# A change to a kernel

A Trainium2 kernel in Tile. Each change is traced through the code before it is run; then its result is given, and at the end why.

## The inputs

From the reference program:

~~~python
D_MODEL = 1024
BATCH = 1
SEQ = 256
DEPTH = 2
N_EVEN = (DEPTH + 1) // 2
N_ODD = DEPTH // 2
EPS = 1e-6
GM_GROUPS = 4
GM_CH = D_MODEL // 8
GM_WIDTH = GM_GROUPS * GM_CH
GM_CHUNK = 128
POOL_WINDOWS = (2, 4, 8, 16)
POOL_GROUPS = len(POOL_WINDOWS)
POOL_CH = D_MODEL // 8
POOL_WIDTH = POOL_GROUPS * POOL_CH
POOL_MAXW = max(POOL_WINDOWS)
EVEN_IN = 2 * GM_WIDTH + POOL_WIDTH
EVEN_MIX = GM_WIDTH + POOL_WIDTH
DA_HEADS = D_MODEL // 128
DA_QK_DIM = 64
DA_V_DIM = 2 * DA_QK_DIM
DA_Q_WIDTH = DA_HEADS * 2 * DA_QK_DIM
DA_V_WIDTH = DA_HEADS * DA_V_DIM
ODD_IN = 2 * DA_Q_WIDTH + DA_V_WIDTH
Q_BLOCK = 128
ROPE_THETA = 10000.0
PEER_HEADS = 8
PEER_NKEYS = 128
PEER_EXPERTS = PEER_NKEYS * PEER_NKEYS
PEER_QDIM = 256
PEER_HALF = PEER_QDIM // 2
PEER_TOPK = 16
PEER_TOKEN_BLOCK = 128
kernel_name = "hybrid_gmlp_pool_diffattn_peer_adaln"
~~~

The reference program's inputs, by name, type and shape:

~~~text
x: float32 [1, 256, 1024]
c: float32 [1, 1024]
positions: int32 [1, 256]
ada_w: float32 [2, 1024, 6144]
ada_b: float32 [2, 6144]
norm_mix: float32 [2, 1024]
norm_ffn: float32 [2, 1024]
ev_w_in: float32 [1, 1024, 1536]
ev_g_v: float32 [1, 512]
ev_w_s: float32 [1, 4, 128, 128]
ev_b_s: float32 [1, 4, 128]
ev_w_pool: float32 [1, 4, 128, 128]
ev_pool_scale: float32 [1, 512]
ev_w_out: float32 [1, 1024, 1024]
od_w_in: float32 [1, 1024, 3072]
od_lam_q1: float32 [1, 64]
od_lam_k1: float32 [1, 64]
od_lam_q2: float32 [1, 64]
od_lam_k2: float32 [1, 64]
od_g_sub: float32 [1, 128]
od_w_out: float32 [1, 1024, 1024]
peer_w_q: float32 [2, 1024, 8, 256]
peer_sub_keys: float32 [2, 8, 2, 128, 128]
peer_u: float32 [2, 16384, 1024]
peer_v: float32 [2, 16384, 1024]
final_norm: float32 [1024]
~~~

## The kernel

This version passes the check below. Parts that the changes do not touch are left out, as marked.

~~~python
import math
from contextlib import ExitStack
import numpy as np
import concourse.bass as bass
import concourse.tile as tile
from concourse import mybir
from concourse._compat import with_exitstack
F32 = mybir.dt.float32
F32R = mybir.dt.float32r
F16 = mybir.dt.float16
I32 = mybir.dt.int32
U32 = mybir.dt.uint32
AF = mybir.ActivationFunctionType
OP = mybir.AluOpType
AX = mybir.AxisListType
P = 128
D = 1024
S = 256
NCH = 8
EPS = 1e-6
HEADS = 8
NKEYS = 128
TOPK = 16
WINDOWS = (2, 4, 8, 16)
ROW = [TOPK // (a + 1) for a in range(TOPK)]
OFF = [sum(ROW[:a]) for a in range(TOPK)]
NCAND = sum(ROW)
NEG = -3.0e38
LAM_INIT = 0.8 - 0.6 * math.exp(-0.3 * 1)
NA = 64
NB = 36
NT = NKEYS - NA - NB
V_ADAB, V_NMIX, V_NFFN, V_FIN, V_GV, V_PS, V_GS, NV = 0, 96, 112, 128, 136, 140, 144, 145
# ... lines 34 to 39 stand in the diff
    nc = tc.nc
    PS = bass.MemoryType.PSUM
    const = ctx.enter_context(tc.tile_pool(name="const", bufs=1))
    raws = ctx.enter_context(tc.tile_pool(name="raws", bufs=4))
    hls = ctx.enter_context(tc.tile_pool(name="hls", bufs=3))
    mm_ps = ctx.enter_context(tc.tile_pool(name="mm_ps", bufs=2, space=PS))
    aux_ps = ctx.enter_context(tc.tile_pool(name="aux_ps", bufs=2, space=PS))
    acc_ps = ctx.enter_context(tc.tile_pool(name="acc_ps", bufs=1, space=PS))
    dram = ctx.enter_context(tc.tile_pool(name="dram", bufs=1, space=bass.MemoryType.DRAM))
    ctx.enter_context(tc.manual_schedule())
    dma = nc.sync.dma_start
    def mm(out_, l, r, start, stop):
        nc.tensor.matmul(out_, l, r, start=start, stop=stop, skip_group_check=True)
# ... lines 53 to 59 stand in the diff
    ident = const.tile([P, P], F32, name="ident")
# ... lines 61 to 66 stand in the diff
                   allow_small_or_imprecise_dtypes=True)
    nc.vector.tensor_scalar(ident, ident, 0.0, None, op0=OP.is_equal)
    nc.vector.memset(ones, 1.0)
    iotar = const.tile([P, P, GT], F16, name="iotar")
    nc.vector.tensor_copy(iotar, iota[:, :, None].to_broadcast([P, P, GT]))
    tabs = const.tile([P, 2, TOPK], F16, name="tabs")
# ... lines 73 to 80 stand in the diff
            self.jobs = []
            self.credit = 0.0
        def add(self, gen):
            self.jobs.append(gen)
        def run(self, budget):
            self.credit += budget
            while self.jobs and self.credit > 0:
                try:
                    self.credit -= next(self.jobs[0])
                except StopIteration:
                    self.jobs.pop(0)
            if not self.jobs:
                self.credit = 0.0
        def flush(self):
            for g in self.jobs:
                for _ in g:
                    pass
            self.jobs = []
            self.credit = 0.0
    side = Side()
    experts = ([("u", i) for i in range(NA + NB)] + [("v", i) for i in range(NT)] +
               [("u", i) for i in range(NA + NB, NKEYS)] + [("v", i) for i in range(NT, NKEYS)])
    stream = []
    for l in range(2):
        stream += [((ev_in, od_in)[l], j) for j in range((12, 24)[l])]
# ... lines 106 to 121 stand in the diff
        lof = lo.rearrange("p a b -> p (a b)")
        nc.scalar.copy(hif, r)
        m = P * head["pool"]
        if m:
            nc.gpsimd.tensor_tensor(lof[:, :m], r[:, :m], hif[:, :m].bitcast(F32), op=OP.subtract)
        if m < D:
# ... lines 128 to 147 stand in the diff
            i = 1 + 3 * m
            if a <= 8 * i and 8 * i + 8 <= b:
                g0 = (V_NMIX, V_NFFN)[m] + 8 * l
                nc.vector.scalar_tensor_tensor(scl[:, l, m, :], mod[l][:, 8 * i:8 * i + 8], 1.0,
# ... lines 152 to 169 stand in the diff
        j = (2 + 3 * m) * 8 + n
        return mod[l][:, j:j + 1]
    class Norm:
        def __init__(self, buf):
            self.buf, self.ss, self.sq, self.n = buf, aux(), [], 0
        def square(self, c):
            q = self.buf(c)
            nc.scalar.activation(q, xt[:, c, :], AF.Square)
            self.sq.append(q)
        def sums(self):
            for q in self.sq:
                mm(self.ss[:, :S], ones, q, self.n == 0, self.n == NCH - 1)
                self.n += 1
            self.sq = []
        def rstd(self, work):
            self.sums()
            r = work.tile([P, S], F32, name="rstd", bufs=1)
            nc.scalar.activation(r, self.ss[:, :S], AF.Sqrt, bias=epst, scale=1.0 / D)
            nc.vector.reciprocal(r, r)
# ... lines 189 to 225 stand in the diff
        cnt_t = work.tile([P, 4, S], F32, name="cnt")
        nc.gpsimd.dma_start(wst, ws)
        nc.gpsimd.dma_start(wpt, wpool)
        nc.gpsimd.dma_start(bsb, bs.to_broadcast([P, 4 * P]).rearrange("p (a b) -> p a b", a=4))
        nc.gpsimd.dma_start(cnt_t, cnt.to_broadcast([P, 4 * S]).rearrange("p (a b) -> p a b", a=4))
        for g in range(4):
            nc.gpsimd.affine_select(wst[:, g, :], wst[:, g, :], pattern=[[1, P]], compare_op=OP.is_ge,
                                    fill=0.0, base=0, channel_multiplier=-1)
        pad = work.tile([P, 4, 16 + S], F32, name="pad")
        nc.gpsimd.memset(pad[:, :, :16], 0.0)
        pd = [work.tile([P, 4, 16 + S], F32, name=f"pd{i}") for i in range(2)]
        for t in pd:
            nc.gpsimd.memset(t[:, :, :16], 0.0)
# ... lines 239 to 254 stand in the diff
                for g in range(4):
                    nc.tensor.transpose(pt[:, g * P:(g + 1) * P], zv[:, g, t * P:(t + 1) * P], ident)
                st = work.tile([P, 6], F32, name="st", bufs=2)
                mv = work.tile([P, 4], F32, name="mv", bufs=2)
                nc.vector.bn_stats(st, pt)
                nc.vector.bn_aggr(mv[:, :2], st)
                nc.scalar.activation(mv[:, 2:3], mv[:, 1:2], AF.Sqrt, bias=epst, scale=1.0)
                nc.vector.reciprocal(mv[:, 3:4], mv[:, 2:3])
                nc.vector.tensor_scalar(vn[:, t, :], pt, mv[:, 0:1], mv[:, 3:4], op0=OP.subtract,
                                        op1=OP.mult)
        def pool_sums():
            cur = pad
            for g, w in enumerate(WINDOWS):
# ... lines 268 to 270 left out
                t = work.tile([P, S], F32, name="pl", bufs=4)
                nc.vector.tensor_mul(t, nxt[:, g, 16:], cnt_t[:, g, :])
                nc.vector.tensor_sub(t, t, pad[:, g, 16:])
                pooled.append(t)
                cur = nxt
        pooled = []
        def pool_mix(g):
# ... lines 278 to 285 stand in the diff
            for n in range(2):
                mm(ps[:, n * P:(n + 1) * P], vn[:, n, g * P:(g + 1) * P], wst[:, g, :], True, True)
            sv = work.tile([P, S], F32, name="sv", bufs=4)
            nc.vector.scalar_tensor_tensor(sv.rearrange("p (a b) -> p a b", a=2),
                                           ps[:, :S].rearrange("p (a b) -> p a b", a=2),
                                           vec[:, V_GV + g:V_GV + g + 1],
# ... lines 292 to 300 stand in the diff
            elif j < 8:
                nc.scalar.copy(pad[:, g, 16:], ps)
            else:
# ... lines 304 to 311 stand in the diff
                gating(0)
                gating(1)
            if j == 7:
                gating(2)
                gating(3)
                pool_sums()
            if j in (9, 10):
# ... lines 319 to 369 stand in the diff
        nc.gpsimd.affine_select(msk, msk, pattern=[[-1, P]], compare_op=OP.is_ge, fill=-1.0e30,
# ... lines 371 to 378 stand in the diff
            m2 = work.tile([P, 2, S], F32, name="m2", bufs=2)
            nc.vector.tensor_mul(qk, pair, cs[:, None, :].to_broadcast([P, 2, S]))
            for q in range(4):
                a, b = slice(32 * q, 32 * q + 32), slice(32 * (q ^ 1), 32 * (q ^ 1) + 32)
                nc.vector.tensor_mul(m2[a], pair[b], sn[a, None, :].to_broadcast([32, 2, S]))
            nc.gpsimd.tensor_add(qk, qk, m2)
            qks[h] = qk
        def scores(h):
            qk = qks.pop(h)
            for m in range(2):
                rows = slice(64 * m, 64 * m + 64)
                for t in range(2):
                    kv = P * (t + 1)
                    mm(acc[2 * (h % 2) + m][:, P * t:P * t + kv], qk[rows, 0, t * P:(t + 1) * P],
                       qk[rows, 1, :kv], True, True)
        def softmax(h):
            ps, zs = [], []
            for m in range(2):
                a = acc[2 * (h % 2) + m]
                dg = a[:, :512].rearrange("p (a b) -> p a b", a=2)[:, :, :P]
                nc.vector.tensor_add(dg, dg, msk[:, None, :].to_broadcast([P, 2, P]))
                mx = work.tile([P, 2], F32, name="mx", bufs=4)
                nc.vector.tensor_reduce(mx[:, 0:1], a[:, :P], axis=AX.X, op=OP.max)
                nc.vector.tensor_reduce(mx[:, 1:2], a[:, P:384], axis=AX.X, op=OP.max)
                nc.vector.tensor_scalar(mx, mx, -0.125, None, op0=OP.mult)
                p = work.tile([P, 384], F32, name="pr", bufs=6)
                z = work.tile([P, 2], F32, name="z", bufs=6)
                nc.scalar.activation(p[:, :P], a[:, :P], AF.Exp, bias=mx[:, 0:1], scale=0.125,
                                     accum_out=z[:, 0:1])
                nc.scalar.activation(p[:, P:], a[:, P:384], AF.Exp, bias=mx[:, 1:2], scale=0.125,
                                     accum_out=z[:, 1:2])
                ps.append(p)
                zs.append(z)
            avs[h] = (ps, zs)
        def combine(h):
# ... lines 414 to 416 left out
            nc.vector.tensor_scalar(z1, z1, neg_lam, None, op0=OP.mult)
            for t, sl in ((0, slice(0, P)), (1, slice(P, 384))):
                nc.vector.tensor_scalar(p1[:, sl], p1[:, sl], z1[:, t:t + 1], None, op0=OP.mult)
                nc.vector.scalar_tensor_tensor(p0[:, sl], p0[:, sl], z0[:, t:t + 1], p1[:, sl],
                                               op0=OP.mult, op1=OP.add)
        def turn(h):
            (p0, _), _ = avs.pop(h)
# ... lines 424 to 426 left out
            nc.scalar.copy(at[:, h], pt[:, :384].rearrange("p (a b) -> p a b", a=3))
        def v_turn(b):
            v = vTs.pop(b)
# ... lines 430 to 435 left out
        def o_of(b):
            po = acc[b]
            for h in (2 * b, 2 * b + 1):
                for t in range(2):
                    dst = po[:, (h % 2) * S + t * P:(h % 2) * S + (t + 1) * P]
                    for k in range(t + 1):
                        mm(dst, at[:, h, t + k, :], vt[:, k, h * P:(h + 1) * P], k == 0, k == t)
            for h in (2 * b, 2 * b + 1):
                for t in range(2):
                    src = po[:, (h % 2) * S + t * P:(h % 2) * S + (t + 1) * P]
                    sq = work.tile([P, P], F32, name="osq", bufs=2)
                    nc.scalar.activation(sq, src, AF.Square, accum_out=oss[:, h, t:t + 1])
        def o_norm(b):
            hs = slice(2 * b, 2 * b + 2)
            nc.scalar.activation(oss[:, hs], oss[:, hs], AF.Sqrt, bias=epst, scale=1.0 / P)
            nc.vector.reciprocal(oss[:, hs], oss[:, hs])
            ons[b] = work.tile([P, 2, 2, P], F32, name="on", bufs=2)
            for k in range(2):
                for t in range(2):
                    src = acc[b][:, k * S + t * P:k * S + (t + 1) * P]
                    nc.vector.tensor_scalar(ons[b][:, k, t, :], src, oss[:, 2 * b + k, t:t + 1], None, op0=OP.mult)
        ons = {}
        def o_turn(b):
            on = ons.pop(b)
            pt = aux()
            for k in range(2):
                for t in range(2):
# ... lines 463 to 470 stand in the diff
        def at_step(j, f, a):
            plan.setdefault(j, []).append((f, a))
        for h in range(HEADS):
# ... lines 474 to 486 stand in the diff
                v = work.tile([P, 2, S], F32, name="vT", bufs=2)
                nc.scalar.copy(v, pair)
# ... lines 489 to 506 stand in the diff
        store = gb[:, :16, :].rearrange("p a b -> p (a b)").rearrange("p (t h n) -> p t h n", t=2, h=16)
        iT = work.tile([P, 2, S], F16, name="iT")
        gp = work.tile([P, 2, S], F16, name="gp")
        def q_scores(j, q):
            sp = aux()
            for k in range(2):
                for t in range(2):
                    mm(sp[:, (2 * t + k) * P:(2 * t + k + 1) * P], q[:, k, t * P:(t + 1) * P],
                       skt[:, j - 1 + k, :], True, True)
            nc.scalar.copy(store[:, :, j - 1:j + 1, :], sp.rearrange("p (t k n) -> p t k n", t=2, k=2))
        scratch = gb[:, 16:, :].rearrange("p a b -> p (a b)")
        cursor = [0]
        def temp(shape):
            n = int(np.prod(shape))
            ap = scratch[:, cursor[0]:cursor[0] + n]
            cursor[0] += n
            assert cursor[0] <= (NB - 16) * S
# ... lines 524 to 528 left out
        def top16(group):
            for vals, idx, src in group:
                nc.vector.max(vals[:, 0:8], src)
            for vals, idx, src in group:
                nc.vector.max_index(idx[:, 0:8], vals[:, 0:8], src)
            for vals, idx, src in group:
                nc.vector.match_replace(src, vals[:, 0:8], src, NEG)
            for vals, idx, src in group:
                nc.vector.max(vals[:, 8:16], src)
            for vals, idx, src in group:
                nc.vector.max_index(idx[:, 8:16], vals[:, 8:16], src)
        def topk_job():
            for t in range(2):
                cursor[0] = 0
                sv = temp((16, TOPK))
                si = temp((16, TOPK))
                sih = temp((16, TOPK // 2)).bitcast(F16).rearrange("p (h q) k -> p h q k", q=2)
                cand = temp((HEADS, NCAND))
                fv = temp((HEADS, TOPK))
                fi = temp((HEADS, TOPK))
                sm = temp((HEADS,))
                sel = temp((HEADS, TOPK, TOPK // 2)).bitcast(F16)
                siu = si.bitcast(U32)
                fiu = fi.bitcast(U32)
                for hp in range(0, 16, 2):
                    top16([(sv[:, k, :], siu[:, k, :], store[:, t, k, :]) for k in (hp, hp + 1)])
                    yield 1500
                nc.vector.tensor_copy(sih, siu.rearrange("p (h q) k -> p h q k", q=2))
                svh = sv.rearrange("p (h q) k -> p h q k", q=2)
                for a in range(8):
                    nc.vector.tensor_add(cand[:, :, OFF[a]:OFF[a] + ROW[a]],
                                         svh[:, :, 0, a:a + 1].to_broadcast([P, HEADS, ROW[a]]),
# ... lines 561 to 584 left out
                look(d1[:, :, None, :].to_broadcast(shp), res[:, 0])
                yield 3600
                nc.scalar.activation(gt, gt, AF.Exp)
                b_f = temp((HEADS, TOPK))
                look(tabs[:, 1, None, None, :].to_broadcast(shp), b_f)
                nc.vector.tensor_sub(b_f, pos_f, b_f)
                yield 3800
                nc.vector.tensor_tensor(sel, b_f[:, :, :, None].to_broadcast(shp),
                                        iota[:, None, None, :TOPK].to_broadcast(shp), op=OP.is_equal)
                yield 2300
                look(sih[:, :, 1, None, :].to_broadcast(shp), res[:, 1])
                nc.vector.tensor_reduce(sm, gt, axis=AX.X, op=OP.add)
                nc.vector.reciprocal(sm, sm)
                nc.vector.tensor_mul(gt, gt, sm[:, :, None].to_broadcast([P, HEADS, TOPK]))
                yield 7000
                pt = aux()
                for k, a in enumerate((res[:, 0], res[:, 1], gt)):
                    nc.tensor.transpose(pt[:, k * P:(k + 1) * P], a.rearrange("p a b -> p (a b)"), ident)
                ts = slice(t * P, (t + 1) * P)
                nc.scalar.copy(iT[:, :, ts], pt[:, :2 * P].rearrange("p (a b) -> p a b", a=2))
                nc.scalar.activation(gp[:, 0, ts], pt[:, 2 * P:3 * P], AF.Copy, scale=GSCALE)
                yield 2600
                nc.vector.scalar_tensor_tensor(gp[:, 1, ts], pt[:, 2 * P:3 * P], GSCALE, gp[:, 0, ts],
                                               op0=OP.mult, op1=OP.subtract)
                yield 300
        def g_job(lo_i, n, parts):
            prev = None
            for t0 in list(range(0, S, GT)) + [None]:
                cur = None
                if t0 is not None:
                    ts = slice(t0, t0 + GT)
                    oa = work.tile([P, P, GT], F16, name="oa", bufs=2)
                    oe = work.tile([P, n, GT], F16, name="oe", bufs=1)
                    ob = work.tile([P, 2, n, GT], F16, name="ob", bufs=2)
                    nc.vector.tensor_tensor(oa, iotar, iT[:, None, 0, ts].to_broadcast([P, P, GT]), op=OP.is_equal)
                    nc.vector.tensor_tensor(oe, iotar[:, lo_i:lo_i + n, :],
                                            iT[:, None, 1, ts].to_broadcast([P, n, GT]), op=OP.is_equal)
                    nc.vector.tensor_mul(ob, oe[:, None, :, :].to_broadcast([P, 2, n, GT]),
                                         gp[:, :, None, ts].to_broadcast([P, 2, n, GT]))
                    cur = (t0, oa, ob)
                if prev is not None:
                    p0, oa, ob = prev
                    g = aux().rearrange("p (t i) -> p t i", t=GT)
                    for k in range(GT):
                        for q in range(2):
                            mm(g[:, k, :n], oa[:, :, k], ob[:, q, :, k], q == 0, q == 1)
# ... lines 631 to 635 left out
                prev = cur
                yield 2450
        def rows2(i):
            if i < NA:
                return ga[:, i:i + 2, :]
# ... lines 641 to 661 stand in the diff
                return
            ch = work.tile([P, 2, S], F32R, name="ch", bufs=2)
            cl = work.tile([P, 2, S], F32R, name="cl", bufs=2)
            src = rows2(i)
            nc.scalar.copy(ch, src)
            nc.vector.tensor_tensor(cl, src, ch.bitcast(F32), op=OP.subtract)
            csp[i] = (ch, cl)
        def v_mm(i, w, c):
            ch, cl = csp[i - i % 2]
            dst = acc[c // 2][:, (c % 2) * S:(c % 2 + 1) * S]
            for n, (a, b) in enumerate(((w[0], ch), (w[0], cl), (w[1], ch))):
                mm(dst, a[:, c, :], b[:, i % 2, :], i == 0 and n == 0 and c % 2 == 0, i == NKEYS - 1 and n == 2)
        for kind, i in experts:
            head["pool"] = 8 if side.jobs and not (kind == "v" and i >= NA) else 2
            if kind == "u":
                if i == NA:
                    side.flush()
# ... lines 679 to 687 stand in the diff
                if i == NKEYS - 1:
                    side.add(g_job(NA, NB + NT, [(gb[:, :, :], NB), (ga[:, :NT, :], NT)]))
                continue
# ... lines 691 to 698 stand in the diff
                    csplit(i + 2)
            if i < NKEYS - 3:
                w = take()
                for c in range(NCH):
                    v_mm(i, w, c)
                if i % 2:
# ... lines 705 to 710 stand in the diff
            for c in (2 * b, 2 * b + 1):
                for k in range(3):
                    v_mm(NKEYS - 3 + k, ws[k], c)
            norm.sums()
            for c in (2 * b, 2 * b + 1):
                nc.vector.scalar_tensor_tensor(xt[:, c, :], acc[b][:, (c % 2) * S:(c % 2 + 1) * S],
                                               gate_of(l, 1, c), xt[:, c, :], op0=OP.mult, op1=OP.add)
                norm.square(c)
        return norm
    norm = None
    for l in range(2):
# ... lines 722 to 728 stand in the diff
            ga = gpool.tile([P, NA, S], F32, name="ga")
            gb = gpool.tile([P, NB, S], F32, name="gb")
            norm = peer(l, ga, gb, work)
    with ExitStack() as es:
        work = es.enter_context(tc.tile_pool(name="fin", bufs=1))
        r = norm.rstd(work)
        for c in range(NCH):
            o = work.tile([P, S], F32, name="o", bufs=8)
            nc.vector.scalar_tensor_tensor(o, xt[:, c, :], vec[:, V_FIN + c:V_FIN + c + 1], r,
                                           op0=OP.mult, op1=OP.mult)
            (dma if c % 2 else nc.scalar.dma_start)(out[:, c, :], o)
def _chunks(v):
    v = np.asarray(v)
    return v.reshape(-1, P).T
def _blocks(w):
    k, n = w.shape
    a = w.reshape(NCH, P, n // 256, 2, P)
    return np.ascontiguousarray(a.transpose(2, 1, 3, 0, 4)).reshape(n // 256, P, 2 * D)
def _layout(i):
    f = lambda k: np.asarray(i[k])
    x = f("x")[0]
    a = {}
    a["xT"] = x.T.reshape(NCH, P, S).transpose(1, 0, 2)
    a["crow"] = f("c").reshape(1, D)
    a["vecs"] = np.concatenate([_chunks(f("ada_b")), _chunks(f("norm_mix")), _chunks(f("norm_ffn")),
                                _chunks(f("final_norm")), _chunks(f("ev_g_v")), _chunks(f("ev_pool_scale")),
                                _chunks(f("od_g_sub"))], axis=1)
    invf = (1.0 / (np.float32(10000.0) ** (np.arange(0, 64, 2, dtype=np.float32) / np.float32(64)))).astype(np.float32)
    cst = np.zeros((P, NK), np.float32)
    cst[:, K_INVF] = np.tile(invf, 4)
    cst[:, K_SIGN] = np.repeat([-1, 1, -1, 1], 32)
    cst[:, K_OFF:K_OFF + TOPK] = OFF
    cst[:, K_DOFF:K_DOFF + TOPK] = np.diff(OFF, prepend=0)
    a["consts_in"] = cst
    a["pos"] = f("positions").astype(np.int32).reshape(1, S)
    a["lamv"] = np.concatenate([f("od_lam_q1")[0], f("od_lam_k1")[0], f("od_lam_q2")[0], f("od_lam_k2")[0]]).reshape(1, 256)
    a["bs"] = f("ev_b_s")[0].reshape(1, 512)
    t = np.arange(S)
    a["cnt"] = np.stack([1.0 / np.minimum(t + 1, w) for w in WINDOWS]).astype(np.float32).reshape(1, 4 * S)
    a["ws"] = f("ev_w_s")[0].transpose(2, 0, 1)
    a["wpool"] = f("ev_w_pool")[0].transpose(1, 0, 2)
    ada = f("ada_w")
    a["ada"] = ada.transpose(0, 2, 1).reshape(2, 24, 2, P, D).transpose(0, 1, 3, 2, 4).reshape(2, 24, P, 2 * D)
    ev = f("ev_w_in")[0]
    a["ev_in"] = _blocks(np.concatenate([ev[:, 512:1024], ev[:, 1024:], ev[:, :512]], axis=1))
    a["ev_out"] = _blocks(f("ev_w_out")[0])
    od = f("od_w_in")[0]
    qk = od[:, :2 * D].reshape(D, 2, HEADS, P).transpose(0, 2, 1, 3).reshape(D, 2 * D)
    a["od_in"] = _blocks(np.concatenate([qk, od[:, 2 * D:]], axis=1))
    a["od_out"] = _blocks(f("od_w_out")[0])
    wq = f("peer_w_q").reshape(2, D, 2 * D)
    a["wq"] = np.stack([_blocks(wq[l]) for l in range(2)])
    a["sk"] = f("peer_sub_keys").reshape(2, 16, P, P).transpose(0, 3, 1, 2).reshape(2, P, 16 * P)
    u = f("peer_u").reshape(2, P, 64, 2, NCH, P)
    a["u_emb"] = u.transpose(0, 2, 5, 3, 4, 1).reshape(2, 64, P, 2 * D)
# ... lines 784 to 788 left out
def kernel(**inputs):
# ... lines 790 to 794 left out
    for n in _NAMES:
        arrays[f"in_{n}_dram"] = lay[n]
        args.append(nc.dram_tensor(f"in_{n}_dram", lay[n].shape, mybir.dt.from_np(lay[n].dtype),
                                   kind="ExternalInput").ap())
    args.append(nc.dram_tensor("out_0_dram", (P, NCH, S), F32, kind="ExternalOutput").ap())
# ... lines 800 to 804 left out
~~~

## The check

Each version is built for the chip and then run in the instruction-level simulator with its race detector on. The run must end, and the outputs must be finite and agree with the reference within bounds. A version can fail by a data race, a semaphore race, a deadlock, NaN or inf, wrong values, a read of memory that it has not written, or a refusal by the build. The simulator fills memory that was never written with NaN and refuses most reads of bytes that still belong to an earlier tile. Tile gives a tile its slot at its first write; tiles of one tag take their slots in the order in which the code first writes them, while other ready work may be reordered; a deadlock over slots is found when the kernel is built.

## Change 1, to the kernel above

~~~diff
--- before.py
+++ after.py
@@ -34,6 +34,7 @@
 K_INVF, K_SIGN, K_OFF, K_DOFF, NK = 0, 1, 2, 18, 34
 GSCALE = 32768.0
 GT = 8
+AHEAD = 3
 @with_exitstack
 def trunk(ctx, tc, xT, crow, vecs, consts_in, pos, lamv, bs, cnt, ws, wpool, ada, ev_in, ev_out,
           od_in, od_out, wq, sk, u_emb, v_emb, out):
@@ -53,7 +54,6 @@
     def aux():
         return aux_ps.tile([P, 512], F32, name="aux")
     xt = const.tile([P, NCH, S], F32, name="xt")
-    dma(xt, xT)
     vec = const.tile([P, NV], F32, name="vec")
     cst = const.tile([P, NK], F32, name="cst")
     c_dram = dram.tile([1, D], F32, name="c_dram")
@@ -61,6 +61,7 @@
     iota = const.tile([P, P], F32, name="iota")
     ones = const.tile([P, P], F32, name="ones")
     epst = const.tile([P, 1], F32, name="epst")
+    junk = const.tile([P, 1], F32, name="junk")
     nc.gpsimd.iota(iota, pattern=[[1, P]], base=0, channel_multiplier=0,
                    allow_small_or_imprecise_dtypes=True)
     nc.gpsimd.iota(ident, pattern=[[1, P]], base=0, channel_multiplier=-1,
@@ -73,8 +74,10 @@
     nc.vector.memset(epst, EPS)
     mod = [const.tile([P, 48], F32, name=f"mod{l}") for l in range(2)]
     scl = const.tile([P, 2, 2, NCH], F32, name="scl")
-    hhi = const.tile([P, NCH, S], F32R, name="hhi")
-    hlo = const.tile([P, NCH, S], F32R, name="hlo")
+    hh = [const.tile([P, NCH, S], F32R, name=f"hh{k}") for k in range(2)]
+    rot = [const.tile([P, S], F32, name=f"rot{k}") for k in range(2)]
+    lam = const.tile([P, 4], F32, name="lam")
+    gs = const.tile([P, 1], F32, name="gs")
     acc = [acc_ps.tile([P, 512], F32, name=f"acc{i}") for i in range(4)]
     class Side:
         def __init__(self):
@@ -106,16 +109,20 @@
         stream += [((ev_out, od_out)[l], j) for j in range(8)]
         stream += [(wq[l], j) for j in range(16)]
         stream += [((u_emb, v_emb)[kind == "v"][l], i) for kind, i in experts]
-    head = {"next": 0, "use": 0, "raw": None, "pool": 4}
-    ready = {}
+    head = {"next": 0, "use": 0, "unit": 0, "pool": 4}
+    ready, units = {}, {}
+    def fetch(k):
+        while head["unit"] <= min(k, len(stream) - 1):
+            u = head["unit"]
+            src, j = stream[u]
+            r = raws.tile([P, 2, D], F32, name="raw")
+            dma(r, src[j // 2].rearrange("p (a b) -> p a b", a=2))
+            units[u], units[u + 1] = r[:, 0, :], r[:, 1, :]
+            head["unit"] = u + 2
     def prep():
         k = head["next"]
-        src, j = stream[k]
-        if j % 2 == 0:
-            r = raws.tile([P, 2, D], F32, name="raw")
-            dma(r, src[j // 2].rearrange("p (a b) -> p a b", a=2))
-            head["raw"] = r
-        r = head["raw"][:, j % 2, :]
+        fetch(k + AHEAD)
+        r = units.pop(k)
         hi = hls.tile([P, NCH, P], F32R, name="hi")
         lo = hls.tile([P, NCH, P], F32R, name="lo")
         hif = hi.rearrange("p a b -> p (a b)")
@@ -128,20 +135,42 @@
             nc.vector.tensor_tensor(lof[:, m:], r[:, m:], hif[:, m:].bitcast(F32), op=OP.subtract)
         ready[k] = (hi, lo)
         head["next"] = k + 1
-    def take(ahead=3):
-        while head["next"] < min(len(stream), head["use"] + ahead):
+    def warm(n=3):
+        while head["next"] < min(len(stream), head["use"] + n):
             prep()
+    def take(n=3):
+        warm(n)
         head["use"] += 1
         return ready.pop(head["use"] - 1)
-    def contract(dst, hi, lo, order=tuple(range(NCH))):
+    PASSES = ((0, 0), (0, 1), (1, 0))
+    def contract(dst, h, order=tuple(range(NCH))):
         w = take()
-        n = 0
-        for c in order:
-            for a, b in ((w[0], hi), (w[0], lo), (w[1], hi)):
-                mm(dst, a[:, c, :], b[:, c, :], n == 0, n == 3 * NCH - 1)
-                n += 1
+        for n, c in enumerate(order):
+            for i, (a, b) in enumerate(PASSES):
+                mm(dst, w[a][:, c, :], h[b][:, c, :], n == i == 0, n == NCH - 1 and i == 2)
     def mm_tile():
         return mm_ps.tile([P, 2, S], F32, name="mm")
+    def run_blocks(n, h, done, order=tuple(range(NCH)), pairs=True):
+        tiles = {}
+        def dst(j):
+            k = j // 2 if pairs or j < 3 else j
+            if k not in tiles:
+                tiles[k] = mm_tile()
+            return tiles[k][:, j % 2 if pairs or j < 3 else 0, :], tiles[k]
+        ws = [take(3 - k) for k in range(3)]
+        ds = [dst(j) for j in range(3)]
+        for m, c in enumerate(order):
+            for j in range(3):
+                for i, (a, b) in enumerate(PASSES):
+                    mm(ds[j][0], ws[j][a][:, c, :], h[b][:, c, :], m == i == 0 and j != 1, m == NCH - 1 and i == 2)
+        for j in range(3):
+            done(j, *ds[j])
+        for j in range(3, n):
+            d = dst(j)
+            contract(d[0], h, order)
+            done(j, *d)
+    def preload(func):
+        nc.scalar.activation(junk, epst, func)
     def mod_done(l, a, b):
         nc.vector.tensor_add(mod[l][:, a:b], mod[l][:, a:b], vec[:, V_ADAB + 48 * l + a:V_ADAB + 48 * l + b])
         for m in range(2):
@@ -152,18 +181,19 @@
                                                vec[:, g0:g0 + 8], op0=OP.add, op1=OP.mult)
         if b == 48:
             nc.vector.tensor_scalar(mod[l][:, 40:], mod[l][:, 40:], 1.0 / GSCALE, None, op0=OP.mult)
-    def ada_job(l, spans, csil, cost=1250, load=False):
-        if load:
-            nc.scalar.dma_start(csil, c_dram.to_broadcast([P, D]))
+    def ada_use(l, un, r, csil):
+        for k in range(2):
+            j = 2 * un + k
+            nc.vector.scalar_tensor_tensor(r[:, k, :], r[:, k, :], 1.0, csil, op0=OP.mult,
+                                           op1=OP.mult, accum_out=mod[l][:, j:j + 1])
+    def ada_job(l, spans, csil, cost):
+        nc.scalar.dma_start(csil, c_dram.to_broadcast([P, D]))
         for a, b in spans:
             for un in range(a // 2, b // 2):
                 r = raws.tile([P, 2, D], F32, name="raw")
                 dma(r, ada[l, un].rearrange("p (a b) -> p a b", a=2))
-                for k in range(2):
-                    j = 2 * un + k
-                    nc.vector.scalar_tensor_tensor(r[:, k, :], r[:, k, :], 1.0, csil, op0=OP.mult,
-                                                   op1=OP.mult, accum_out=mod[l][:, j:j + 1])
-                    yield cost
+                ada_use(l, un, r, csil)
+                yield cost
             mod_done(l, a, b)
             yield 200
     def gate_of(l, m, n):
@@ -189,37 +219,59 @@
             return r
     def sq_tiles(work):
         return lambda c: work.tile([P, S], F32, name="sq", bufs=3)
-    def modulate(norm, l, m, work):
-        r = norm.rstd(work)
+    def modulate(r, l, m, work):
         hs = {}
         for c in range(NCH + 1):
             if c < NCH:
                 h = work.tile([P, S], F32, name="hmod", bufs=3)
                 nc.vector.scalar_tensor_tensor(h, xt[:, c, :], scl[:, l, m, c:c + 1], r, op0=OP.mult, op1=OP.mult)
                 sh = mod[l][:, 24 * m + c:24 * m + c + 1]
-                nc.scalar.activation(hhi[:, c, :], h, AF.Identity, bias=sh)
+                nc.scalar.activation(hh[0][:, c, :], h, AF.Identity, bias=sh)
                 hs[c] = (h, sh)
             if c:
                 h, sh = hs.pop(c - 1)
-                nc.vector.scalar_tensor_tensor(hlo[:, c - 1, :], h, sh, hhi[:, c - 1, :].bitcast(F32),
+                nc.vector.scalar_tensor_tensor(hh[1][:, c - 1, :], h, sh, hh[0][:, c - 1, :].bitcast(F32),
                                                op0=OP.add, op1=OP.subtract)
-    def out_proj(l, hi, lo, order, norm):
-        for j in range(NCH):
-            ps = mm_tile()
-            contract(ps[:, 0, :], hi, lo, order)
+    def renorm(norm, l, m, work):
+        head["pool"] = 8
+        warm(1)
+        r = norm.rstd(work)
+        warm(3)
+        modulate(r, l, m, work)
+    def out_proj(l, y, order, norm):
+        def done(j, ps, _):
             norm.sums()
-            nc.vector.scalar_tensor_tensor(xt[:, j, :], ps[:, 0, :], gate_of(l, 0, j), xt[:, j, :],
+            nc.vector.scalar_tensor_tensor(xt[:, j, :], ps, gate_of(l, 0, j), xt[:, j, :],
                                            op0=OP.mult, op1=OP.add)
+            if j == NCH - 3:
+                preload(AF.Sqrt)
             norm.square(j)
-            side.run(1000)
+            side.run(1300)
+        run_blocks(NCH, y, done, order, pairs=False)
     def mixer0(work):
         csil = work.tile([P, D], F32, name="csil")
         nc.scalar.dma_start(csil, crow.to_broadcast([P, D]))
         nc.scalar.dma_start(vec, vecs)
         nc.scalar.dma_start(cst, consts_in)
         nc.scalar.activation(csil, csil, AF.Silu)
-        nc.vector.tensor_copy(tabs, cst[:, K_OFF:K_OFF + 2 * TOPK].rearrange("p (a b) -> p a b", a=2))
         nc.scalar.dma_start(c_dram, csil[0:1, :])
+        adaq = []
+        def ada_fetch(n):
+            for un in range(ada_fetch.next, ada_fetch.next + n):
+                r = work.tile([P, 2, D], F32, name="adaw", bufs=8)
+                dma(r, ada[0, un].rearrange("p (a b) -> p a b", a=2))
+                adaq.append((un, r))
+            ada_fetch.next += n
+        ada_fetch.next = 0
+        def ada_rest():
+            for a, b in ((16, 24), (24, 40)):
+                for _ in range(a // 2, b // 2):
+                    ada_use(0, *adaq.pop(0), csil)
+                    yield 2300
+                    if ada_fetch.next < 20:
+                        ada_fetch(1)
+                mod_done(0, a, b)
+                yield 200
         wst = work.tile([P, 4, P], F32, name="wst")
         wpt = work.tile([P, 4, P], F32, name="wpt")
         bsb = work.tile([P, 4, P], F32, name="bsb")
@@ -239,16 +291,25 @@
         zu = work.tile([P, 4, S], F32, name="zu")
         zv = work.tile([P, 4, S], F32, name="zv")
         vn = work.tile([P, 2, 512], F32, name="vn")
-        yhi = work.tile([P, NCH, S], F32R, name="yhi")
-        ylo = work.tile([P, NCH, S], F32R, name="ylo")
+        yy = [work.tile([P, NCH, S], F32R, name=f"yy{k}") for k in range(2)]
+        ada_fetch(1)
+        dma(xt, xT)
+        ada_fetch(7)
         norm = Norm(sq_tiles(work))
         for c in range(NCH):
             norm.square(c)
             norm.sums()
-        for _ in ada_job(0, ((0, 16),), csil):
-            pass
-        modulate(norm, 0, 0, work)
-        side.add(ada_job(0, ((16, 24), (24, 40), (40, 48)), csil))
+        for _ in range(2):
+            ada_use(0, *adaq.pop(0), csil)
+        r = norm.rstd(work)
+        for _ in range(6):
+            ada_use(0, *adaq.pop(0), csil)
+        mod_done(0, 0, 16)
+        warm()
+        ada_fetch(8)
+        modulate(r, 0, 0, work)
+        nc.vector.tensor_copy(tabs, cst[:, K_OFF:K_OFF + 2 * TOPK].rearrange("p (a b) -> p a b", a=2))
+        side.add(ada_rest())
         def vnorm():
             for t in range(2):
                 pt = aux()
@@ -278,8 +339,8 @@
             ps = aux()
             mm(ps[:, :S], wpt[:, g, :], pooled[g], True, True)
             ls = vec[:, V_PS + g:V_PS + g + 1]
-            nc.scalar.activation(yhi[:, 4 + g, :], ps[:, :S], AF.Identity, scale=ls)
-            nc.vector.scalar_tensor_tensor(ylo[:, 4 + g, :], ps[:, :S], ls, yhi[:, 4 + g, :].bitcast(F32),
+            nc.scalar.activation(yy[0][:, 4 + g, :], ps[:, :S], AF.Identity, scale=ls)
+            nc.vector.scalar_tensor_tensor(yy[1][:, 4 + g, :], ps[:, :S], ls, yy[0][:, 4 + g, :].bitcast(F32),
                                            op0=OP.mult, op1=OP.subtract)
         def gating(g):
             ps = aux()
@@ -292,9 +353,7 @@
                                            bsb[:, g:g + 1, :].to_broadcast([P, 2, P]), op0=OP.mult, op1=OP.add)
             svs.append(sv)
         svs = []
-        for j in range(12):
-            ps = mm_tile()[:, 0, :]
-            contract(ps, hhi, hlo)
+        def done(j, ps, _):
             g = j % 4
             if j < 4:
                 nc.scalar.activation(zv[:, g, :], ps, AF.Gelu)
@@ -304,8 +363,8 @@
                 y = work.tile([P, S], F32, name="ya", bufs=2)
                 nc.scalar.activation(y, ps, AF.Gelu)
                 nc.vector.tensor_mul(y, y, svs[g])
-                nc.scalar.copy(yhi[:, g, :], y)
-                nc.vector.tensor_tensor(ylo[:, g, :], y, yhi[:, g, :].bitcast(F32), op=OP.subtract)
+                nc.scalar.copy(yy[0][:, g, :], y)
+                nc.vector.tensor_tensor(yy[1][:, g, :], y, yy[0][:, g, :].bitcast(F32), op=OP.subtract)
             if j == 4:
                 vnorm()
             if j == 6:
@@ -319,51 +378,16 @@
                 pool_mix(2 * j - 18)
                 pool_mix(2 * j - 17)
             side.run(900)
+        run_blocks(12, hh, done, pairs=False)
         norm = Norm(sq_tiles(work))
-        out_proj(0, yhi, ylo, (4, 5, 6, 7, 0, 1, 2, 3), norm)
+        out_proj(0, yy, (4, 5, 6, 7, 0, 1, 2, 3), norm)
         side.flush()
         return norm
     def mixer1(work, norm):
-        posi = work.tile([P, S], I32, name="posi")
-        nc.gpsimd.dma_start(posi, pos.to_broadcast([P, S]))
-        lamt = work.tile([P, 4, 64], F32, name="lamt")
-        nc.gpsimd.dma_start(lamt, lamv.to_broadcast([P, 256]).rearrange("p (a b) -> p a b", a=4))
-        modulate(norm, 1, 0, work)
-        ang = work.tile([P, S], F32, name="ang")
-        nrot = work.tile([P, 2, S], F32, name="nrot")
-        cs = work.tile([P, S], F32, name="cs")
-        sn = work.tile([P, S], F32, name="sn")
-        nc.gpsimd.tensor_copy(ang, posi)
-        nc.vector.tensor_scalar(ang, ang, cst[:, K_INVF:K_INVF + 1], None, op0=OP.mult)
-        two_pi = 2.0 * math.pi
-        c1 = 6.28125
-        c2 = float(np.float32(np.round((two_pi - c1) * 2 ** 20) / 2 ** 20))
-        c3 = float(np.float32(two_pi - c1 - c2))
-        magic = 12582912.0
-        for k in range(2):
-            n = nrot[:, k, :]
-            nc.vector.tensor_scalar(n, ang, 1.0 / two_pi, 0.25 * k, op0=OP.mult, op1=OP.add)
-            nc.vector.tensor_scalar(n, n, magic, None, op0=OP.add)
-            nc.vector.tensor_scalar(n, n, -magic, None, op0=OP.add)
-            red = (sn, cs)[k]
-            nc.vector.scalar_tensor_tensor(red, n, -c1, ang, op0=OP.mult, op1=OP.add)
-            nc.vector.scalar_tensor_tensor(red, n, -c2, red, op0=OP.mult, op1=OP.add)
-            nc.vector.scalar_tensor_tensor(red, n, -c3, red, op0=OP.mult, op1=OP.add)
-            if k:
-                nc.vector.tensor_scalar(red, red, 0.5 * math.pi, None, op0=OP.add)
-            nc.vector.tensor_scalar(red, red, 3.141592, -3.141592, op0=OP.min, op1=OP.max)
-            nc.scalar.activation(red, red, AF.Sin)
-        nc.vector.tensor_scalar(sn, sn, cst[:, K_SIGN:K_SIGN + 1], None, op0=OP.mult)
-        lam = work.tile([P, 4], F32, name="lam")
-        for k in range(2):
-            nc.vector.scalar_tensor_tensor(lamt[:, 2 * k, :], lamt[:, 2 * k, :], 1.0, lamt[:, 2 * k + 1, :],
-                                           op0=OP.mult, op1=OP.mult, accum_out=lam[:, k:k + 1])
-        nc.scalar.activation(lam[:, :2], lam[:, :2], AF.Exp)
-        nc.vector.tensor_sub(lam[:, 2:3], lam[:, 1:2], lam[:, 0:1])
-        nc.vector.tensor_scalar(lam[:, 2:3], lam[:, 2:3], -LAM_INIT, None, op0=OP.add)
+        renorm(norm, 1, 0, work)
+        preload(AF.Exp)
+        sn, cs = rot
         neg_lam = lam[:, 2:3]
-        gs = work.tile([P, 1], F32, name="gs")
-        nc.vector.tensor_scalar(gs, vec[:, V_GS:V_GS + 1], 1.0 - LAM_INIT, None, op0=OP.mult)
         vt = work.tile([P, 2, D], F32, name="vt")
         msk = work.tile([P, P], F32, name="msk")
         nc.gpsimd.memset(msk, 0.0)
@@ -371,8 +395,7 @@
                                 base=0, channel_multiplier=1)
         at = work.tile([P, HEADS, 3, P], F32, name="at")
         oss = work.tile([P, HEADS, 2], F32, name="oss")
-        yhi = work.tile([P, NCH, S], F32R, name="yhi")
-        ylo = work.tile([P, NCH, S], F32R, name="ylo")
+        yy = [work.tile([P, NCH, S], F32R, name=f"yy{k}") for k in range(2)]
         qks, avs, vTs = {}, {}, {}
         def rope(h, pair):
             qk = work.tile([P, 2, S], F32, name="qk", bufs=3)
@@ -463,8 +486,8 @@
                     nc.tensor.transpose(pt[:, (2 * k + t) * P:(2 * k + t + 1) * P], on[:, k, t, :], ident)
             src = pt.rearrange("p (a b) -> p a b", a=2)
             hs = slice(2 * b, 2 * b + 2)
-            nc.scalar.activation(yhi[:, hs, :], src, AF.Identity, scale=gs)
-            nc.vector.scalar_tensor_tensor(ylo[:, hs, :], src, gs, yhi[:, hs, :].bitcast(F32),
+            nc.scalar.activation(yy[0][:, hs, :], src, AF.Identity, scale=gs)
+            nc.vector.scalar_tensor_tensor(yy[1][:, hs, :], src, gs, yy[0][:, hs, :].bitcast(F32),
                                            op0=OP.mult, op1=OP.subtract)
         head["pool"] = 8
         plan = {}
@@ -474,13 +497,13 @@
             at_step(2 * h + 3, scores, h)
             at_step(2 * h + 3, softmax, h)
             at_step(2 * h + 5, combine, h)
-            at_step(2 * h + 6, turn, h)
+            at_step(2 * h + 7, turn, h)
         for b in range(4):
-            at_step(16 + 2 * b + 2, v_turn, b)
-        for j in range(24):
-            if j % 2 == 0:
-                pair = mm_tile()
-            contract(pair[:, j % 2, :], hhi, hlo)
+            at_step(18 + 2 * b, v_turn, b)
+            at_step(20 + 2 * b, o_of, b)
+            at_step(21 + 2 * b, o_norm, b)
+            at_step(22 + 2 * b, o_turn, b)
+        def done(j, _, pair):
             if j % 2 and j < 16:
                 rope(j // 2, pair)
             elif j % 2:
@@ -489,18 +512,51 @@
                 vTs[(j - 17) // 2] = v
             for f, a in plan.pop(j, []):
                 f(a)
+        run_blocks(24, hh, done)
         for j in sorted(plan):
             for f, a in plan[j]:
                 f(a)
-        for b in range(4):
-            o_of(b)
-        for b in range(4):
-            o_norm(b)
-            o_turn(b)
         head["pool"] = 4
         norm = Norm(sq_tiles(work))
-        out_proj(1, yhi, ylo, tuple(range(NCH)), norm)
+        out_proj(1, yy, tuple(range(NCH)), norm)
         return norm
+    def rope_tables(posi, lamt, ang, n):
+        nc.gpsimd.dma_start(posi, pos.to_broadcast([P, S]))
+        nc.gpsimd.dma_start(lamt, lamv.to_broadcast([P, 256]).rearrange("p (a b) -> p a b", a=4))
+        yield 20000
+        nc.gpsimd.tensor_copy(ang, posi)
+        yield 2500
+        nc.vector.tensor_scalar(ang, ang, cst[:, K_INVF:K_INVF + 1], None, op0=OP.mult)
+        two_pi = 2.0 * math.pi
+        c1 = 6.28125
+        c2 = float(np.float32(np.round((two_pi - c1) * 2 ** 20) / 2 ** 20))
+        c3 = float(np.float32(two_pi - c1 - c2))
+        magic = 12582912.0
+        for k in range(2):
+            red = rot[k]
+            nc.vector.tensor_scalar(n, ang, 1.0 / two_pi, 0.25 * k, op0=OP.mult, op1=OP.add)
+            nc.vector.tensor_scalar(n, n, magic, None, op0=OP.add)
+            nc.vector.tensor_scalar(n, n, -magic, None, op0=OP.add)
+            nc.vector.scalar_tensor_tensor(red, n, -c1, ang, op0=OP.mult, op1=OP.add)
+            nc.vector.scalar_tensor_tensor(red, n, -c2, red, op0=OP.mult, op1=OP.add)
+            nc.vector.scalar_tensor_tensor(red, n, -c3, red, op0=OP.mult, op1=OP.add)
+            if k:
+                nc.vector.tensor_scalar(red, red, 0.5 * math.pi, None, op0=OP.add)
+            nc.vector.tensor_scalar(red, red, 3.141592, -3.141592, op0=OP.min, op1=OP.max)
+            yield 4000
+        for k in range(2):
+            nc.vector.scalar_tensor_tensor(lamt[:, 2 * k, :], lamt[:, 2 * k, :], 1.0, lamt[:, 2 * k + 1, :],
+                                           op0=OP.mult, op1=OP.mult, accum_out=lam[:, k:k + 1])
+        yield 3000
+        for k in range(2):
+            nc.scalar.activation(rot[k], rot[k], AF.Sin)
+        nc.scalar.activation(lam[:, :2], lam[:, :2], AF.Exp)
+        yield 5000
+        nc.vector.tensor_scalar(rot[0], rot[0], cst[:, K_SIGN:K_SIGN + 1], None, op0=OP.mult)
+        nc.vector.tensor_sub(lam[:, 2:3], lam[:, 1:2], lam[:, 0:1])
+        nc.vector.tensor_scalar(lam[:, 2:3], lam[:, 2:3], -LAM_INIT, None, op0=OP.add)
+        nc.vector.tensor_scalar(gs, vec[:, V_GS:V_GS + 1], 1.0 - LAM_INIT, None, op0=OP.mult)
+        yield 800
     def peer(l, ga, gb, work):
         skt = ga[:, NA - 8:NA, :].rearrange("p a b -> p (a b)").rearrange("p (a b) -> p a b", a=16)
         nc.scalar.dma_start(skt, sk[l].rearrange("p (a b) -> p a b", a=16))
@@ -641,21 +697,21 @@
             if i < NA + NB:
                 return gb[:, i - NA:i - NA + 2, :]
             return ga[:, i - NA - NB:i - NA - NB + 2, :]
-        head["pool"] = 4
-        late = None
-        for j in range(16):
-            if j % 2 == 0:
-                pair = mm_tile()
-            contract(pair[:, j % 2, :], hhi, hlo)
+        late = []
+        def q_done(j, _, pair):
+            head["pool"] = 4
             if late and j % 2 == 0:
-                q_scores(*late)
+                q_scores(*late.pop())
             if j % 2:
                 q = ga[:, NA - 12 + j // 2 % 2 * 2:NA - 10 + j // 2 % 2 * 2, :]
                 nc.scalar.copy(q, pair)
-                late = (j, q)
+                late.append((j, q))
+        run_blocks(16, hh, q_done)
         side.add(topk_job())
         if l == 0:
-            side.add(ada_job(1, ((0, 16),), gb[:, NB - 4:, :].rearrange("p a b -> p (a b)"), 4000, True))
+            csil = gb[:, NB - 4:, :].rearrange("p a b -> p (a b)")
+            side.add(ada_job(0, ((40, 48),), csil, 8000))
+            side.add(ada_job(1, ((0, 8),), csil, 8000))
         csp = {}
         def csplit(i):
             if i in csp or i >= NKEYS:
@@ -679,9 +735,9 @@
                     side.add(g_job(0, NA, [(ga[:, :NA, :], NA)]))
                 if i % 2 == 0:
                     pair = mm_tile()
-                contract(pair[:, i % 2, :], hhi, hlo)
+                contract(pair[:, i % 2, :], hh)
                 if i == 0:
-                    q_scores(*late)
+                    q_scores(*late.pop())
                 if i % 2:
                     nc.scalar.activation(rows2(i - 1), pair, AF.Gelu)
                 side.run(2500)
@@ -691,8 +747,12 @@
             if i == 0 or i == NA:
                 side.flush()
             if i == NA and l == 0:
-                csil = ga[:, NT + 4:NT + 8, :].rearrange("p a b -> p (a b)")
-                side.add(ada_job(1, ((16, 24), (24, 40), (40, 48)), csil, 4500, True))
+                free = lambda k, n: ga[:, NT + 4 + k:NT + 4 + k + n, :]
+                side.add(rope_tables(free(4, 1)[:, 0, :].bitcast(I32),
+                                     free(5, 1).rearrange("p a (b c) -> p (a b) c", b=4),
+                                     free(6, 1)[:, 0, :], free(7, 1)[:, 0, :]))
+                side.add(ada_job(1, ((8, 16), (16, 24), (24, 40), (40, 48)),
+                                 free(0, 4).rearrange("p a b -> p (a b)"), 7500))
             if i % 2 == 0:
                 csplit(i)
                 if i + 2 not in (NA, NT):
@@ -705,6 +765,7 @@
                     csp.pop(i - 1)
                 side.run(2500)
         side.flush()
+        preload(AF.Sqrt)
         norm = Norm(lambda c: ga[:, NT + 4 + c, :])
         ws = [take(3 - k) for k in range(3)]
         for b in range(4):
@@ -722,7 +783,7 @@
         with ExitStack() as es:
             work = es.enter_context(tc.tile_pool(name=f"mix{l}", bufs=1))
             norm = mixer0(work) if l == 0 else mixer1(work, norm)
-            modulate(norm, l, 1, work)
+            renorm(norm, l, 1, work)
         with ExitStack() as es:
             gpool = es.enter_context(tc.tile_pool(name=f"gp{l}", bufs=1))
             work = es.enter_context(tc.tile_pool(name=f"peer{l}", bufs=1))
~~~

### Trace

1. Hunks in order.
- `AHEAD = 3`; `dma(xt, xT)` moves into mixer0; const gains `junk`, `rot0`, `rot1`, `lam`, `gs`; `hhi`/`hlo` become `hh[0]`/`hh[1]`.
- `fetch`/`units` prefetch tag `raw` (4 slots); `prep`, `warm`, `take` follow.
- `run_blocks` interleaves three output blocks over two `mm` PSUM tiles; `preload` writes `junk`.
- `ada_use`/`ada_job` are split; `renorm` is added and `out_proj` is rewritten.
- mixer0 adds tag `adaw`, `bufs=8`, and `ada_rest`; `yhi`/`ylo` become `yy`.
- mixer1 loses the rope tables, and attention steps are spread over the plan.
- `rope_tables` runs as a side job on rows of `ga`.
- peer: `late` becomes a list, and ada spans are regrouped.

2. Prefetch. For k=0, `fetch(3)` loads tiles (0,1) and (2,3). For k=1, `fetch(4)` adds (4,5), so three tiles are live out of four slots. Middle k=21: units 21 to 25, again three tiles. At the end `min(k, len(stream) - 1)` stops it. Are unit pairs always aligned? Segments are 12, 24, 8, 16, 100, 28, 28, 100, all even, so `src[j // 2]` is right. An `ada_job` tile is written and consumed before the next yield, one at a time, beside at most three others. Four slots hold them.

3. `hls` has three slots for each of `hi` and `lo`. `[take(3 - k) for k in range(3)]` needs three ready in all: `take(3)` fills up to use+3, `take(2)` and `take(1)` add none. For j=3, `take(3)` prepares three more after the first three blocks' matmuls have been issued. No slot waits on a later matmul.

4. PSUM flags in `run_blocks`. `m == i == 0 and j != 1`: j=0 starts the bank of tile 0, clearing its bits; j=1 then writes columns 256 to 511 without start, finds clear bits and overwrites. The Trainium skill's PSUM page gives this idiom: first_mm only on the first matmul of the bank, disjoint columns. j=2 starts another bank. With pairs, j=3 starts in j=2's bank, but j=2's sum is finished, and the clear touches bits, not data. Without pairs, keys are 0, 0, 1, 3, 4 and so on; no clash. Two `mm` slots cover the two open tiles.

5. Is the gate ready before `out_proj(0)`? mixer0 gives 900 per `done`, and a unit costs 2300. Credits: unit 8 at call 1 (-1400), unit 9 at call 3, unit 10 at call 6, unit 11 at call 8 (-2000). Call 11 has 700, resumes, fetches and runs `mod_done(0, 16, 24)`. There are 12 calls, so columns 16 to 23 are written before `gate_of(0, 0, j)` reads them. `side.flush()` finishes 24 to 39 before `renorm(norm, l, 1, work)`.

6. Unit counts: `ada_fetch(1)` and `ada_fetch(7)` give 8, with 2+6 pops. `ada_fetch(8)` gives 8 to 15, and four more come from `ada_rest`, whose 4+8=12 pops match. Columns 40 to 47 come in layer 0's peer from `ada_job(0, ((40, 48),), ...)`, flushed at the latest at u with i == NA, ahead of `gate_of(0, 1, c)`.

7. Space. What does `adaw` cost? `[P, 2, D]` F32 is 2·1024·4 = 8192 bytes per partition, times 8 = 65536. The growth is large, so the total is formed in bytes per partition.
- const: xt 8192, vec 580, cst 136, ident+iota+ones 1536, epst+junk 8, iotar 2048, tabs 64, mod 384, scl 128, hh 16384, rot 2048, lam+gs 20: 31528.
- raws: 4·8192 = 32768.
- hls: 3·(4096+4096) = 24576.
- Always open: 88872.
- mix0: csil 4096, adaw 65536, wst+wpt+bsb 6144, cnt 4096, pad+pd0+pd1 3·4352 = 13056, zu+zv+vn 12288, yy 16384, rstd 1024, sq 3072, hmod 3072, st+mv about 80, pl 4096, sv 4096, ya 2048: about 139088.
- Sum: about 227960 bytes, or 222.6 KiB.

8. Against which limit? The Trainium skill's SBUF page states 224 KiB active per partition, of which about 208 KiB (212992 bytes) remain after the 16 KiB SWDGE descriptor scratch. This kernel issues `nc.gpsimd.dma_start(wst, ws)`, so that scratch is needed. The sum is some 14970 bytes over. Could tags share? Each name here is its own tag with its own slots in one pool, and const, raws and hls stay open around it. Without `adaw`, mix0 stood near 160 KiB; the new tag overflows it. Lines 790 to 794, which might set up the context, are left out; nothing printed changes the scratch.

9. Cross-check with the peer phase: ga 65536, gb 36864, oa 4096, oe 1024, ob 4096, ch+cl 8192, iT+gp 2048 = 121856, with 88872 = 210728. That is under about 212,800 by about 2,100 bytes before small paddings, so the peer still fits. `NB = 36` in the kernel sits just below 208 KiB, consistent with that limit.

10. Remaining places. mixer1: `o_of(0)` at j=20 writes acc[0]; the last softmax is at j=17, and `turn(1)` at 9. `o_of(3)` at 26 follows `turn(7)` at 21 and `v_turn(3)` at 24. `vTs[b]` is set at j=17+2b, before `v_turn(b)` at 18+2b. All in order.

11. `rope_tables` uses ga rows NT+8 to NT+11 = 36 to 39, and csil uses 32 to 35. At v with i=64 those rows' v products have been issued, and late u rows occupy 0 to 27. `norm` reuses 32 to 39 only after `side.flush()`. `rot`, `lam` and `gs` are written before mixer1 reads them; `sn, cs = rot` matches `rot[0]` scaled by the sign. `mod_done(1, 8, 16)` makes scl for m=0; (24, 40) makes it for m=1.

12. `late`: j=1 appends, j=2 pops; j=15 appends, and u with i=0 pops. `preload` writes `junk` from `epst`, initialised by memset. Both close.

13. Weighing. Dataflow, PSUM flags and slot counts hold in every place followed. The one fault is mixer0's footprint, about 222.6 KiB against about 208 KiB, met at build on every schedule. The forecast is a refusal for lack of SBUF space; the doubt is whether the hidden setup leaves the full 224 KiB, into which the sum would just fit.

Verdict before the run: the build refuses it (chance of passing: 30 in 100).

### Result

The version was refused by the build.

~~~text
ValueError: Not enough space for pool "mix0" with 135.875 kb per partition, max_allocated=0 in MemoryType.SB. There was 120.90625 kb per partition left
  Pool allocated at kernel.py:784
  line 862, in kernel: trunk(tc, *args)
~~~

## Trying a fix

Steps 7 and 8 found it: pool "mix0" asks 135.875 kb where 120.90625 remain, 14.96875 too much. One `adaw` slot is 8 kb, so two must go; six slots then require the `ada_fetch` calls, which put eight tiles in flight, to stop at six.

~~~diff
--- before.py
+++ after.py
@@ -259,5 +259,5 @@
         def ada_fetch(n):
             for un in range(ada_fetch.next, ada_fetch.next + n):
-                r = work.tile([P, 2, D], F32, name="adaw", bufs=8)
+                r = work.tile([P, 2, D], F32, name="adaw", bufs=6)
                 dma(r, ada[0, un].rearrange("p (a b) -> p a b", a=2))
                 adaq.append((un, r))
@@ -295,5 +295,5 @@
         ada_fetch(1)
         dma(xt, xT)
-        ada_fetch(7)
+        ada_fetch(5)
         norm = Norm(sq_tiles(work))
         for c in range(NCH):
@@ -302,4 +302,5 @@
         for _ in range(2):
             ada_use(0, *adaq.pop(0), csil)
+        ada_fetch(2)
         r = norm.rstd(work)
         for _ in range(6):
@@ -307,5 +308,5 @@
         mod_done(0, 0, 16)
         warm()
-        ada_fetch(8)
+        ada_fetch(6)
         modulate(r, 0, 0, work)
         nc.vector.tensor_copy(tabs, cst[:, K_OFF:K_OFF + 2 * TOPK].rearrange("p (a b) -> p a b", a=2))
~~~

`mix0` falls to 119.875 kb, 1.03125 below what remains. Six tiles are fetched, two used, two fetched, six used; then six are fetched and `ada_rest` replaces each after its use up to unit 20, so no fetch waits on a use written later. The peer pools, about 119 kb by the printed tiles, come next and should fit, though left-out lines may add tiles. A fault hidden behind the refusal remains possible. Chance of passing: 80 in 100.

The patched version passed the check.

The patched version passed, though not on a chip: `bufs=6` with matching `ada_fetch` counts cures the fault and adds no needless order. It gives up two tiles of read-ahead and keeps the rest of the change. No hunk was run alone, so whether six slots would pass with the old counts is not shown. The forecast's "up to unit 20" is one too many: `ada_fetch.next < 20` ends at unit 19.

## Why change 1 failed

The deciding rule is in the message: a pool must fit in what the pools open around it leave, here `const`, `raws` and `hls`. Every tag of `mix0` holds its own slots while the pool is open. Before the change the weight tiles of `ada_job` in `mixer0` came from the tag `raw`, whose slots were already counted in `raws`, and no tag `adaw` existed.

On a chip. The build refuses this version, so no program exists and nothing reaches a chip.

The trace in hindsight. The trace's forecast was right. Steps 7 and 8 decided it. Step 7's 139088 bytes for `mix0` comes 48 bytes short of the message's 135.875 kb, which is the padding of `st` and `mv`.

Step 8 is false in "mix0 stood near 160 KiB": without `adaw` the pool takes 73600 bytes, about 71.9 KiB, and it is the total with the always-open pools that is about 158.8 KiB. Its 14970 bytes over is an estimate; the message gives 15328.

The result settles the doubt in step 13: the full 224 KiB is not available to the pools. The pass of the patched version bears out step 9: the peer pools fit too.

To carry over. When a change adds a tag to an SBUF pool, or slots or bytes to a tag, add up slots times bytes over all tags of that pool and of every SBUF pool open around it, and compare with the roughly 208 KiB per partition that remain after the descriptor scratch.
